# A change to a kernel

A Trainium2 kernel in Tile. Each change is traced through the code before it is run; then its result is given, and at the end why.

## The inputs

From the reference program:

~~~python
D_MODEL = 1024
BATCH = 1
SEQ = 256
DEPTH = 2
N_EVEN = (DEPTH + 1) // 2
N_ODD = DEPTH // 2
HEAD_DIM = 64
CONV_W = 3
A_W = D_MODEL // 2
B_W = D_MODEL - A_W
POOL_WINDOWS = (2, 4, 8, 16)
N_POOL = len(POOL_WINDOWS)
POOL_G = B_W // N_POOL
EV_IN_W = 3 * A_W + B_W
MIX_W = A_W + B_W
H_FOX = D_MODEL // (2 * HEAD_DIM)
H_MOBA = D_MODEL // (2 * HEAD_DIM)
H_ATT = H_FOX + H_MOBA
ATT_W = H_ATT * HEAD_DIM
OD_IN_W = 3 * ATT_W + H_FOX
ATTN_SCALE = HEAD_DIM ** -0.5
FOX_Q_BLOCK = 128
MOBA_BLOCK = 256
MOBA_TOPK = 3
MOBA_Q_CHUNK = 32
T5_BUCKETS = 32
T5_MAX_DIST = 128
FORGET_BIAS_INIT = 2.0
D_FF = 2816
RMS_EPS = 1e-6
DEPTH_2 = 1
N_SB_HEADS = 8
N_DIFF_HEADS = 4
N_DIFF_MAPS = 2 * N_DIFF_HEADS
SB_WIDTH = N_SB_HEADS * HEAD_DIM
DIFF_V_DIM = 2 * HEAD_DIM
DIFF_WIDTH = N_DIFF_HEADS * DIFF_V_DIM
DIFF_QK_WIDTH = N_DIFF_MAPS * HEAD_DIM
MIX_WIDTH = SB_WIDTH + DIFF_WIDTH
IN_PROJ_WIDTH = 3 * SB_WIDTH + 2 * DIFF_QK_WIDTH + DIFF_WIDTH
CONV_WIDTH = 3
PLE_DIM = 256
def setup_inputs(seed=0):
    out = dict(first_inputs(seed))
    for name, value in second_inputs(seed + 1).items():
        if name != "x":
            out[name + "_2"] = value
    return out
def setup_inputs(seed=0):
    import zlib
    import numpy as np
    out = dict(_drawn_inputs(seed))
    spreads = {}
    factors = {'ffn_conv_b': 5.917,
     'lambda_q1_2': 6.802,
     'lambda_k1_2': 5.757,
     'lambda_q2_2': 171.904,
     'g_subln_2': 2.678,
     'conv_b_2': 4.535,
     'g_ple_2': 24.791,
     'lambda_k2_2': 64.0}
    for name, (base, spread) in spreads.items():
        noise = np.random.default_rng([zlib.crc32(name.encode()), seed]).standard_normal(out[name].shape)
        drawn = base * np.exp(spread * noise) if base else spread * noise
        out[name] = jnp.asarray(drawn.astype(out[name].dtype))
    for name, factor in factors.items():
        out[name] = (out[name] * factor).astype(out[name].dtype)
    return out
~~~

## The kernel

This version passes the check below. Parts that the changes do not touch are left out, as marked.

~~~python
import math
from contextlib import ExitStack
import numpy as np
import concourse.bass as bass
import concourse.tile as tile
from concourse import mybir
from concourse._compat import with_exitstack
F32 = mybir.dt.float32
F32R = mybir.dt.float32r
AF = mybir.ActivationFunctionType
OP = mybir.AluOpType
PSUM = bass.MemoryType.PSUM
DRAM = bass.MemoryType.DRAM
P = 128
S = 256
D = 1024
KC = D // P
D_FF = 2816
NJ = D_FF // P
EPS = 1e-6
BIG = 1e30
VB = 344
LAMBDA_INIT = 0.8 - 0.6 * math.exp(-0.3 * 0)
LAG = 2
TAIL = 3
AHEAD = 5
RAW_BUFS = 4
W_BUFS = 8
WAVE = 4
WARM = 16
AFTER_FFN = [0, 2, 4, 6, 1, 3, 5, 7]
def ffn_order():
    steps = []
    held = NJ - TAIL - 2
    for j in range(NJ):
        steps.append(("in", j))
        if LAG <= j < held + LAG:
            steps.append(("out", j - LAG))
    return steps + [("out", j) for j in range(held, NJ)]
def unit_list():
    u = []
    def col(name, sel, c):
        u.append(("col", name, sel, c, 1024))
    def ffn(w_in, w_out, sel):
        for kind, j in ffn_order():
            if kind == "in":
                col(w_in, sel, j * P)
                col(w_in, sel, D_FF + j * P)
            else:
                u.append(("row", w_out, sel, j * P, 1024))
    for g in range(4):
        col("ev_w_in", 0, 1536 + g * P)
# ... lines 53 to 55 left out
    for n in range(KC):
        col("ev_w_out", 0, n * P)
    ffn("ffn_w_in", "ffn_w_out", 0)
    for b in (2, 0, 1):
        for k0, k1 in ((0, 3), (3, 6), (6, 8)):
# ... lines 61 to 84 left out
UNITS = unit_list()
def block_list():
    sizes = [1, 1, 1, 1]
    blocks, i = [], 0
    while i < len(UNITS):
        n = sizes[len(blocks)] if len(blocks) < len(sizes) else 2
        blocks.append(list(range(i, min(i + n, len(UNITS)))))
        i += n
    return blocks
BLOCKS = block_list()
def pack_weights(inp):
    out = np.empty(P * sum(u[4] for u in UNITS), np.float32)
    at = 0
# ... lines 98 to 116 left out
SMALL = {}
def small_layout():
    at = 0
    for name, n in (("g_mix0", 8), ("evc", 12), ("pscale", 4), ("g_mix1", 8), ("g_ffn0", 8), ("g_ffn1", 8),
                    ("g_fin1", 8), ("g_attn2", 8), ("g_ffn2", 8), ("g_ple2", 8), ("g_fin2", 8),
                    ("cw0", 66), ("cb0", 22), ("cw1", 66), ("cb1", 22), ("cw2", 132), ("cb2", 44), ("gsub", 1),
                    ("bf", 8), ("lam", 256)):
        SMALL[name] = (at, n)
        at += n
    return at
N_SMALL = small_layout()
def pack_small(inp):
    out = np.empty((P, N_SMALL), np.float32)
    def put(name, a):
        at, n = SMALL[name]
        out[:, at:at + n] = a
    def vec(a):
        return a.reshape(-1, P).T
    def conv(a):
        return a.reshape(3, -1, P).transpose(2, 1, 0).reshape(P, -1)
# ... lines 137 to 156 left out
CONST = {}
def const_layout():
    at = 0
    for name, n in (("ident", 128), ("triu", 128), ("trin", 128), ("cmask", 256), ("smask", 384), ("icnt", 64)):
        CONST[name] = (at, n)
        at += n
    return at
N_CONST = const_layout()
def bucket(d):
    if d < 16:
        return max(d, 0)
    return min(16 + int(math.log(d / 16) / math.log(128 / 16) * 16), 31)
def pack_const():
    out = np.zeros((P, N_CONST), np.float32)
    def put(name, a):
        at, n = CONST[name]
        out[:, at:at + n] = a
# ... lines 174 to 177 left out
    above = np.where(j <= i, 0.0, BIG)
# ... lines 179 to 184 left out
    for m in range(383):
        d = 255 - m
        if d >= 0:
            hot[bucket(d), m] = -1.0
        else:
            hot[32:40, m] = BIG
    return out, hot
@with_exitstack
def body(ctx: ExitStack, tc, x_t, p_t, wts, small, const, hot, poolw, rel, out):
    nc = tc.nc
    cp = ctx.enter_context(tc.tile_pool(name="consts", bufs=1))
    raw = ctx.enter_context(tc.tile_pool(name="raw", bufs=RAW_BUFS))
    wp = ctx.enter_context(tc.tile_pool(name="wp", bufs=W_BUFS))
    act = ctx.enter_context(tc.tile_pool(name="act", bufs=1))
    work = ctx.enter_context(tc.tile_pool(name="work", bufs=2))
    tiny = ctx.enter_context(tc.tile_pool(name="tiny", bufs=4))
    psum = ctx.enter_context(tc.tile_pool(name="psum", bufs=1, space=PSUM))
    dram = ctx.enter_context(tc.tile_pool(name="dram", bufs=1, space=DRAM))
    ctx.enter_context(tc.manual_schedule(engines={mybir.EngineType.PE}))
    V, A, T, G = nc.vector, nc.scalar, nc.tensor, nc.gpsimd
    def mm_bank():
        return psum.tile([P, 512], F32, name="mm", bufs=3)
    def acc_bank():
        return psum.tile([P, 512], F32, name="acc", bufs=4)
    def pv_bank():
        return psum.tile([P, 512], F32, name="pv", bufs=1)
    def chunk_tile(name, bufs):
        return work.tile([P, 384], F32, name=name, bufs=bufs)
    def l_tile():
        return chunk_tile("L", 4)
    def e_tile():
        return chunk_tile("E", 4)
    def m_tile():
        return chunk_tile("fm", 2)
    def y_tile():
        return work.tile([P, S], F32, name="fy", bufs=2)
    def pair_tile():
        return work.tile([P, 2, S], F32, name="ug", bufs=3)
    def halves(bank):
        return bank.rearrange("p (a s) -> p a s", a=2)
    ACT_ORDER = {mybir.EngineType.Activation}
    A.preload_act_table(AF.Silu)
    h = act.tile([P, KC, S], F32, name="h")
    sm = cp.tile([P, N_SMALL], F32, name="sm")
    cn = cp.tile([P, N_CONST], F32, name="cn")
    relt = cp.tile([32, 16], F32, name="relt")
    poolt = act.tile([P, 4 * P], F32, name="win", bufs=3)
    hotb = act.tile([P, 4 * P], F32, name="win", bufs=3)[:32, :384]
    hotm = act.tile([P, 4 * P], F32, name="win", bufs=3)[:8, :384]
    g0 = cp.tile([P, 8], F32, name="g0")
    nc.sync.dma_start(g0, small[:, 0:8])
    nc.sync.dma_start(h[:, 0:4], x_t[:, 0:4])
    def late_loads(stage):
        if stage == 0:
            nc.sync.dma_start(h[:, 4:8], x_t[:, 4:8])
        elif stage == 1:
            nc.sync.dma_start(sm, small)
            nc.sync.dma_start(cn, const)
        elif stage == 2:
            nc.sync.dma_start(poolt, poolw)
        else:
            nc.scalar.dma_start(hotb, hot[0:32])
            nc.scalar.dma_start(hotm, hot[32:40])
            nc.scalar.dma_start(relt, rel)
    def sv(name, i=None):
        at, m = SMALL[name]
        return sm[:, at:at + m] if i is None else sm[:, at + i:at + i + 1]
    def cv(name):
        at, m = CONST[name]
        return cn[:, at:at + m]
    ident = cv("ident")
    ones = cp.tile([P, P], F32, name="ones")
    V.memset(ones, 1.0)
    nones = cp.tile([P, P], F32, name="nones")
    V.memset(nones, -1.0)
    warm = pv_bank()
    for _ in range(WARM):
        T.matmul(warm[:, :P], ones, ones, start=True, stop=True)
    mh = cp.tile([P, 2], F32, name="mh")
    G.memset(mh, -0.5)
    state = {"unit": 0, "split": 0, "blk": 0, "at": 0, "held": None}
    rawt, split = {}, {}
    block_of = {i: b for b, blk in enumerate(BLOCKS) for i in blk}
    def load_block():
        b = state["blk"]
        n = sum(UNITS[i][4] for i in BLOCKS[b])
        t = raw.tile([P, 2 * 1032], F32, name="raw")
        cuts = (0, 512, n) if b == 0 else (0, n)
        for c0, c1 in zip(cuts, cuts[1:]):
            nc.sync.dma_start(t[:, c0:c1], bass.AP(tensor=wts.tensor, offset=wts.offset + state["at"] + c0,
                                                   ap=[[n, P], [1, c1 - c0]]))
        if b == 0:
            late_loads(0)
        elif b in (1, 4):
            late_loads((b + 2) // 3)
        at = 0
        for i in BLOCKS[b]:
            rawt[i] = t[:, at:at + UNITS[i][4]]
            at += UNITS[i][4]
        state["at"] += P * n
        state["blk"] += 1
    def split_unit():
# ... lines 287 to 292 left out
        hi = wp.tile([P, 1032], F32R, name="whi")
        lo = wp.tile([P, 1032], F32R, name="wlo")
        cuts = (0, 512, n) if i < 2 else (0, n)
        for c0, c1 in zip(cuts, cuts[1:]):
            if i == 0:
                V.tensor_copy(hi[:, c0:c1], r[:, c0:c1])
            else:
                A.copy(hi[:, c0:c1], r[:, c0:c1])
            V.tensor_tensor(lo[:, c0:c1], r[:, c0:c1], hi[:, c0:c1].bitcast(F32), op=OP.subtract)
        split[i] = (hi, lo)
    def take(kind, name):
        i = state["unit"]
        assert UNITS[i][0] == kind and UNITS[i][1] == name, (UNITS[i], kind, name)
        state["unit"] += 1
        first = i if state["held"] is None else state["held"]
        while state["split"] <= min(i + AHEAD, first + W_BUFS - 1, len(UNITS) - 1):
            split_unit()
        return split.pop(i)
    def take_group(kind, name, n, held=None):
        state["held"] = state["unit"] if held is None else held
        ws = [take(kind, name) for _ in range(n)]
        state["held"] = None
        return ws
    started = {}
    def mm3(ps, bank, ahi, alo, bhi, blo, last=False):
        for n, (a, b) in enumerate(((ahi, bhi), (ahi, blo), (alo, bhi))):
            first = id(bank) not in started
            started[id(bank)] = bank
            T.matmul(ps, a, b, start=first, stop=last and n == 2, skip_group_check=True)
    xhi = act.tile([P, KC, S], F32R, name="xhi")
    xlo = act.tile([P, KC, S], F32R, name="xlo")
    yhi = act.tile([P, KC, S], F32R, name="yhi")
    ylo = act.tile([P, KC, S], F32R, name="ylo")
    def put_x(c, g):
        A.activation(xhi[:, c], h[:, c], AF.Copy, scale=g[:, c:c + 1])
        V.scalar_tensor_tensor(xlo[:, c], h[:, c], g[:, c:c + 1], xhi[:, c].bitcast(F32), op0=OP.mult,
                               op1=OP.subtract)
    def put_y(c, src, tiles=None):
        a, b = tiles or (yhi[:, c], ylo[:, c])
        A.copy(a, src)
        V.tensor_tensor(b, src, a.bitcast(F32), op=OP.subtract)
    def square_sum(chunks, scale=None):
        s = work.tile([P, S], F32, name="ssum")
        for i, c in enumerate(chunks):
            q = s if i == 0 else work.tile([P, S], F32, name="sq")
            if scale is None:
                A.activation(q, h[:, c], AF.Square)
            else:
                A.activation(q, h[:, c], AF.Square, scale=scale[:, c:c + 1])
            if i:
                V.tensor_tensor(s, s, q, op=OP.add)
        return s
    def mean_cols(sums, size, eps=EPS):
        pn = pv_bank()
        for t in range(2):
            for i, s in enumerate(sums):
                T.matmul(pn[:, 2 * t:2 * t + 2], s[:, t * P:(t + 1) * P], ones[:, 0:2], start=i == 0,
                         stop=i == len(sums) - 1)
        m = tiny.tile([P, 2], F32, name="mcol")
        V.tensor_scalar(m, pn[:, 0:4:2], 1.0 / size, eps, op0=OP.mult, op1=OP.add)
        return m
    def rsqrt_cols(m):
        r = tiny.tile([P, 2], F32, name="rcol")
        G.tensor_tensor(r, m, mh, op=OP.pow)
        return r
    def rows_of(r, dst, neg=None):
        pr = pv_bank()
        for t in range(2):
            T.matmul(pr[:, t * P:(t + 1) * P], r[:, t:t + 1].to_broadcast([P, P]), ident, start=True, stop=True)
        if neg is not None:
            A.activation(neg, pr[:, :S], AF.Copy, scale=-0.125)
        A.copy(dst, pr[:, :S])
    def norm_cols(chunks):
        return rsqrt_cols(mean_cols([square_sum(chunks)], D))
    def row_tile():
        return work.tile([P, 2, S], F32, name="rrow", bufs=2)
    def project(name, n, bank, order=range(KC), by_unit=False, held=None, between=None):
        ws = take_group("col", name, n, held)
        last = order[-1]
        todo = [(k, i) for i in range(n) for k in order] if by_unit else [(k, i) for k in order for i in range(n)]
        for at, (k, i) in enumerate(todo):
            if between and at == len(todo) // 2:
                between()
            hi, lo = ws[i]
            mm3(bank[:, i * S:(i + 1) * S], bank, hi[:, k * P:(k + 1) * P], lo[:, k * P:(k + 1) * P],
                xhi[:, k], xlo[:, k], last=k == last)
    def shifted(dst, src, w, b=None):
        if b is None:
            A.activation(dst, src, AF.Copy, scale=w[:, 2:3])
        else:
            A.activation(dst, src, AF.Identity, scale=w[:, 2:3], bias=b)
        V.scalar_tensor_tensor(dst[:, 1:], src[:, :S - 1], w[:, 1:2], dst[:, 1:], op0=OP.mult, op1=OP.add)
        V.scalar_tensor_tensor(dst[:, 2:], src[:, :S - 2], w[:, 0:1], dst[:, 2:], op0=OP.mult, op1=OP.add)
    def finish(n, ps, g):
        V.tensor_tensor(h[:, n], ps, h[:, n], op=OP.add)
        if g is not None:
            put_x(n, g)
    class OutProject:
        def __init__(self, name, g, order):
            self.name, self.g, self.order = name, g, order
            self.banks, self.ws, self.at = None, None, 0
        def piece(self):
            if self.banks is None:
                self.banks = [mm_bank() for _ in range(WAVE // 2)]
                self.ws = take_group("col", self.name, WAVE)
            k = self.order[self.at]
            self.at += 1
            for n in range(WAVE):
                hi, lo = self.ws[n]
                b = self.banks[n // 2]
                mm3(b[:, (n % 2) * S:(n % 2 + 1) * S], b, hi[:, k * P:(k + 1) * P], lo[:, k * P:(k + 1) * P],
                    yhi[:, k], ylo[:, k], last=self.at == KC)
        def rest(self):
            while self.at < KC:
                self.piece()
            for n in range(WAVE):
                finish(n, self.banks[n // 2][:, (n % 2) * S:(n % 2 + 1) * S], self.g)
            for n in range(WAVE, KC):
                b = acc_bank()
                hi, lo = take("col", self.name)
                for k in range(KC):
                    mm3(b[:, :S], b, hi[:, k * P:(k + 1) * P], lo[:, k * P:(k + 1) * P], yhi[:, k], ylo[:, k],
                        last=k == KC - 1)
                finish(n, b[:, :S], self.g)
    def ffn(l, w_in, w_out, order, g, after_first=None):
        two = l == 2
        rr = row_tile()
        accs = [acc_bank() for _ in range(4)]
        banks, tail, r = {}, [], []
        def norm():
            r.append(norm_cols(order))
        def elementwise(j):
            bank = banks.pop(j)
            ug = pair_tile()
            V.tensor_tensor(ug, halves(bank), rr[:, 1:2].to_broadcast([P, 2, S]), op=OP.mult)
            a = l_tile()[:, :S]
            cw = sv(f"cw{l}")
            shifted(a, ug[:, 0], cw[:, 3 * j:3 * j + 3], sv(f"cb{l}", j))
            val = ug[:, 1]
            if two:
                val = e_tile()[:, :S]
                shifted(val, ug[:, 1], cw[:, 3 * (NJ + j):3 * (NJ + j) + 3], sv(f"cb{l}", NJ + j))
            z = m_tile()[:, :S]
            A.activation(z, a, AF.Gelu_apprx_tanh if two else AF.Silu)
            y = y_tile()
            V.tensor_tensor(y, z, val, op=OP.mult)
            put_y(j % KC, y)
        def product(j, w, n, last):
            bank = accs[n // 2]
            hi, lo = w
            mm3(bank[:, (n % 2) * S:(n % 2 + 1) * S], bank, hi[:, n * P:(n + 1) * P], lo[:, n * P:(n + 1) * P],
                yhi[:, j % KC], ylo[:, j % KC], last=last)
        for kind, j in ffn_order():
            if kind == "in":
                banks[j] = mm_bank()
                if j == 0:
                    project(w_in, 2, banks[j], order=order)
                    continue
                project(w_in, 2, banks[j], order=order, between=norm if j == 1 else None)
                if j == 1 and after_first:
                    after_first()
                if j == 1:
                    rows_of(r[0], rr[:, 1])
                    elementwise(0)
                elementwise(j)
            else:
                if j < NJ - TAIL:
                    w = take("row", w_out)
                    for n in range(KC):
                        product(j, w, n, False)
                elif not tail:
                    tail = list(zip(range(j, NJ), take_group("row", w_out, TAIL)))
        for n in AFTER_FFN:
            for j, w in tail:
                product(j, w, n, j == NJ - 1)
            finish(n, accs[n // 2][:, (n % 2) * S:(n % 2 + 1) * S], g)
    load_block()
    for c in range(KC):
        put_x(c, g0)
    rr = row_tile()
    banks = []
    for i in range(2):
        b = mm_bank()
        project("ev_w_in", 2, b, by_unit=i == 0)
        banks.append(b)
        if i == 0:
            r = norm_cols(range(KC))
        else:
            rows_of(r, rr[:, 1])
            late_loads(3)
    pooled = []
    def pool_inputs(g2):
        u2 = pair_tile()
        V.tensor_tensor(u2, halves(banks[g2]), rr[:, 1:2].to_broadcast([P, 2, S]), op=OP.mult)
        for i in range(2):
            gi = 2 * g2 + i
            w = 2 << gi
            u = cur = u2[:, i]
            step = 1
            while step < w:
                nxt = l_tile()[:, :S]
                A.copy(nxt[:, :step], cur[:, :step])
                V.tensor_tensor(nxt[:, step:], cur[:, step:], cur[:, :S - step], op=OP.add)
                cur = nxt
                step *= 2
            pp = chunk_tile("pt", 4)[:, :S]
            V.tensor_tensor(pp[:, :16], cur[:, :16], cv("icnt")[:, 16 * gi:16 * gi + 16], op=OP.mult)
            V.tensor_tensor(pp[:, :16], pp[:, :16], u[:, :16], op=OP.subtract)
            V.scalar_tensor_tensor(pp[:, 16:], cur[:, 16:], 1.0 / w, u[:, 16:], op0=OP.mult, op1=OP.subtract)
            pooled.append(pp)
    def pool_outputs(gi):
        pb = pv_bank()
        T.matmul(pb[:, :S], poolt[:, gi * P:(gi + 1) * P], pooled[gi], start=True, stop=True)
        y = y_tile()
        V.tensor_scalar(y, pb[:, :S], sv("pscale", gi), None, op0=OP.mult)
        put_y(4 + gi, y)
    def gated(c, b1, b2):
        cvt = pair_tile()
        V.tensor_tensor(cvt, halves(b1), rr[:, 1:2].to_broadcast([P, 2, S]), op=OP.mult)
        pr = m_tile()[:, :S]
        V.tensor_tensor(pr, cvt[:, 0], cvt[:, 1], op=OP.mult)
        a = l_tile()[:, :S]
        shifted(a, pr, sv("evc")[:, 3 * c:3 * c + 3])
        gb = e_tile()[:, :S]
        V.tensor_tensor(gb, b2[:, :S], rr[:, 1], op=OP.mult)
        y = y_tile()
        V.tensor_tensor(y, gb, a, op=OP.mult)
        put_y(c, y)
    pool_inputs(0)
    for c in range(4):
        b1, b2 = mm_bank(), acc_bank()
        project("ev_w_in", 2, b1)
        project("ev_w_in", 1, b2)
        if c == 0:
            pool_inputs(1)
        gated(c, b1, b2)
        if c >= 2:
            for gi in (2 * c - 4, 2 * c - 3):
                pool_outputs(gi)
    tables = dram.tile([2, 8, P, 384], F32, name="tables")
    for i in range(2):
        pb = pv_bank()
        T.matmul(pb[:8, :384], relt[:, 8 * i:8 * i + 8], hotb, start=True, stop=True)
        tb = work.tile([8, 384], F32, name="tb", bufs=1)
        V.tensor_tensor(tb, pb[:8, :384], hotm, op=OP.add)
        nc.scalar.dma_start(tables[i], tb[:, None, :].to_broadcast([8, P, 384]))
    def window_tile():
        return act.tile([P, 4 * P], F32, name="win", bufs=3).rearrange("p (a s) -> p a s", a=2)
    def window(i, c):
        t = window_tile()
        src = tables[i, 2 * c]
        nc.scalar.dma_start(t, bass.AP(tensor=src.tensor, offset=src.offset + 127,
                                       ap=[[383, P], [384 * P, 2], [1, S]]))
        return t
    OutProject("ev_w_out", sv("g_ffn0"), [0, 1, 2, 4, 5, 6, 7, 3]).rest()
    ffn(0, "ffn_w_in", "ffn_w_out", list(range(KC)), sv("g_mix1"))
    def values(name, blocks, width, units, order, after):
        for b in range(blocks):
            banks = [mm_bank() if b % 2 == 0 else acc_bank() for _ in range(2)]
            for k0, k1 in units:
                hi, lo = take("vcol", name)
                for k in range(k0, k1):
                    o = (k - k0) * width
                    for t in range(2):
                        mm3(banks[t][:, :width], banks[t], xhi[:, order[k], t * P:(t + 1) * P],
                            xlo[:, order[k], t * P:(t + 1) * P], hi[:, o:o + width], lo[:, o:o + width],
                            last=k == KC - 1)
            after(b, banks)
    class Chunk:
        due = (5, 12, 14)
        due_last = (5, 10, 13)
        def __init__(self, i, name, rr, v):
            self.i, self.name, self.rr, self.v = i, name, rr, v
        def half(self, i):
            if i == 0:
                self.bank = mm_bank()
            hi, lo = take("col", self.name)
            for k in range(KC):
                mm3(self.bank[:, i * S:(i + 1) * S], self.bank, hi[:, k * P:(k + 1) * P], lo[:, k * P:(k + 1) * P],
                    xhi[:, k], xlo[:, k], last=k == KC - 1)
            if i == 1:
                self.qk = pair_tile()
                V.tensor_tensor(self.qk, halves(self.bank), self.rr, op=OP.mult)
    def attend(chunks, out_project):
        n = len(chunks)
        todo = []
# ... lines 579 to 596 left out
    def logits(qk):
        pss = [acc_bank(), acc_bank()]
        for c0, c1, n in ((0, 128, 128), (128, 384, 256)):
            for a in range(2):
                sl = slice(64 * a, 64 * a + 64)
                T.matmul(pss[a][:, c0:c1], qk[sl, 0, c0:c0 + 128], qk[sl, 1, 0:n], start=True, stop=True)
        return pss
    def exps(ps, b0, b1):
        L = l_tile()
        mn = tiny.tile([P, 2], F32, name="mn", bufs=6)
        V.tensor_tensor_reduce(L[:, 0:128], ps[:, 0:128], b0, 1.0, 3e38, OP.add, OP.min, mn[:, 0:1])
        V.tensor_tensor_reduce(L[:, 128:384], ps[:, 128:384], b1, 1.0, 3e38, OP.add, OP.min, mn[:, 1:2])
        E = e_tile()
        den = tiny.tile([P, 2], F32, name="den", bufs=6)
        A.activation(E[:, 0:128], L[:, 0:128], AF.Exp, bias=mn[:, 0:1], scale=-1.0, accum_out=den[:, 0:1])
        A.activation(E[:, 128:384], L[:, 128:384], AF.Exp, bias=mn[:, 1:2], scale=-1.0, accum_out=den[:, 1:2])
        rd = tiny.tile([P, 2], F32, name="rd", bufs=6)
        V.reciprocal(rd, den)
        return E, rd
    def normalise(E, rd):
        V.tensor_scalar(E[:, 0:128], E[:, 0:128], rd[:, 0:1], None, op0=OP.mult)
        V.tensor_scalar(E[:, 128:384], E[:, 128:384], rd[:, 1:2], None, op0=OP.mult)
        return E
    def transposed(E):
        pt = acc_bank()
        for i in range(3):
            T.transpose(pt[:, i * P:(i + 1) * P], E[:, i * P:(i + 1) * P], ident)
        w = chunk_tile("pt", 4)
        A.copy(w, pt[:, :384])
        return w
    def weigh(pb, ws, v, c0, n):
        for cs, ks, t in (((0, 256), (0, 256), 0), ((128, 256), (256, 384), 1)):
            for a, w in enumerate(ws):
                T.matmul(pb[n * a:n * a + n, cs[0]:cs[1]], v[:, t, c0 + n * a:c0 + n * a + n], w[:, ks[0]:ks[1]],
                         start=t == 0, stop=t == 1, skip_group_check=True)
    v1 = act.tile([P, 2, D], F32, name="v")
    zf = tiny.tile([P, 2, 8], F32, name="zf", bufs=1)
    lf = tiny.tile([P, 2, 8], F32, name="lf", bufs=1)
    fq = tiny.tile([P, 2, 8], F32, name="fq", bufs=1)
    fscr = dram.tile([8, S], F32, name="fscr")
    rr = row_tile()
    got = {}
    def forget_rates():
        e = tiny.tile([P, 2, 8], F32, name="lfe", bufs=1)
        V.scalar_tensor_tensor(e, zf, -1.0, zf, op0=OP.mult, op1=OP.min)
        A.activation(e, e, AF.Exp)
        A.activation(e, e, AF.Ln, bias=1.0)
        V.scalar_tensor_tensor(lf, zf, 0.0, e, op0=OP.min, op1=OP.subtract)
    def forget_sums():
        triu = cv("triu")
        pb = pv_bank()
        T.matmul(pb[:8, 0:128], lf[:, 0], triu, start=True, stop=True)
        T.matmul(pb[:8, 128:256], lf[:, 1], triu, start=True, stop=False, skip_group_check=True)
        T.matmul(pb[:8, 128:256], lf[:, 0], ones, start=False, stop=True, skip_group_check=True)
        fr = work.tile([8, S], F32, name="tb", bufs=1)
        V.tensor_copy(fr, pb[:8, :256])
        nc.scalar.dma_start(fscr, fr)
        pc = pv_bank()
        T.matmul(pc[:, 0:8], triu, lf[:, 0], start=True, stop=True)
        T.matmul(pc[:, 8:16], triu, lf[:, 1], start=True, stop=False, skip_group_check=True)
        T.matmul(pc[:, 8:16], ones, lf[:, 0], start=False, stop=True, skip_group_check=True)
        V.tensor_copy(fq, pc[:, 0:16].rearrange("p (a s) -> p a s", a=2))
    def forget_rows(c):
        t = window_tile()
        src = fscr[2 * c]
        nc.scalar.dma_start(t, bass.AP(tensor=src.tensor, offset=src.offset, ap=[[0, P], [1, 2 * S]]))
        return t
    def after_values1(b, banks):
        at, n = ((2 * VB, D - 2 * VB), (0, VB), (VB, VB))[b]
        if b == 0:
            got["r"] = norm_cols(AFTER_FFN)
        r = got["r"]
        def evacuate():
            for t in range(2):
                A.activation(v1[:, t, at:at + n], banks[t][:, :n], AF.Copy, scale=r[:, t:t + 1])
        if b == 0:
            for t in range(2):
                V.scalar_tensor_tensor(zf[:, t], banks[t][:, n:n + 8], r[:, t:t + 1], sv("bf"), op0=OP.mult,
                                       op1=OP.add)
            with tc.manual_schedule(engines=ACT_ORDER):
                evacuate()
                A.preload_act_table_set("natural_log_exp_and_others")
                forget_rates()
            return
        evacuate()
        if b == 1:
            rows_of(r, rr[:, 1], rr[:, 0])
            forget_sums()
    values("od_w_in", 3, VB, ((0, 3), (3, 6), (6, 8)), list(range(KC)), after_values1)
    class Soft(Chunk):
        def __init__(self, *args):
            super().__init__(*args)
            self.steps = (self.scores, self.turn, self.mix)
            self.b = forget_rows(self.i) if self.i < 2 else None
        def scores(self):
            b = self.b or (forget_rows(self.i) if self.i < 4 else window(0, self.i - 4))
            self.E = []
            for a, ps in enumerate(logits(self.qk)):
# ... lines 695 to 703 left out
                else:
                    b0, b1 = b[:, a, 128:256], b[:, a]
                self.E.append(normalise(*exps(ps, b0, b1)))
        def turn(self):
            self.w = [transposed(E) for E in self.E]
        def mix(self):
            pb = pv_bank()
            weigh(pb, self.w, self.v, 2 * self.i * 64, 64)
            put_y(self.i, pb[:, :S])
    attend([Soft(i, "od_w_in", rr, v1) for i in range(8)], OutProject("od_w_out", sv("g_ffn1"), list(range(KC))))
    gfa = cp.tile([P, 8], F32, name="gfa")
    gs8 = cp.tile([P, 1], F32, name="gs8")
    nlam = cp.tile([P, 1], F32, name="nlam")
    def make_lambda():
        V.tensor_scalar(gs8, sv("gsub"), 1.0 - LAMBDA_INIT, None, op0=OP.mult)
        lm = sv("lam")
        ls = tiny.tile([P, 2], F32, name="ls", bufs=1)
        for i in range(2):
            lj = tiny.tile([P, 64], F32, name="lj", bufs=1)
            V.tensor_tensor(lj, lm[:, 128 * i:128 * i + 64], lm[:, 128 * i + 64:128 * i + 128], op=OP.mult)
            V.tensor_reduce(ls[:, i:i + 1], lj, mybir.AxisListType.X, OP.add)
        A.activation(ls, ls, AF.Exp)
        V.tensor_tensor(nlam, ls[:, 1:2], ls[:, 0:1], op=OP.subtract)
        V.tensor_scalar(nlam, nlam, LAMBDA_INIT, None, op0=OP.subtract)
    V.tensor_tensor(gfa, sv("g_fin1"), sv("g_attn2"), op=OP.mult)
    ffn(1, "ffn_w_in", "ffn_w_out", list(range(KC)), gfa)
    rr = row_tile()
    r1w = work.tile([P, S], F32, name="r1w", bufs=1)
    v2 = act.tile([P, 2, D], F32, name="v")
    def after_values2(b, banks):
        if b == 0:
            r1 = norm_cols(AFTER_FFN)
            m2 = mean_cols([square_sum(AFTER_FFN, sv("g_fin1"))], D, 0.0)
            q1 = tiny.tile([P, 2], F32, name="q1")
            V.tensor_tensor(q1, r1, r1, op=OP.mult)
            V.tensor_tensor(q1, q1, m2, op=OP.mult)
            V.tensor_scalar(q1, q1, EPS, None, op0=OP.add)
            r12 = tiny.tile([P, 2], F32, name="r12")
            V.tensor_tensor(r12, r1, rsqrt_cols(q1), op=OP.mult)
            got["r"], got["r1"] = r12, r1
        r = got["r"]
        at = 512 * (1 - b)
        with tc.manual_schedule(engines=ACT_ORDER):
            for t in range(2):
                A.activation(v2[:, t, at:at + 512], banks[t], AF.Copy, scale=r[:, t:t + 1])
            if b == 0:
                A.preload_act_table_set("natural_log_exp_and_others")
                make_lambda()
        if b == 1:
            rows_of(r, rr[:, 1], rr[:, 0])
    values("w_in_2", 2, 512, tuple((k, k + 2) for k in range(0, KC, 2)), list(range(KC)), after_values2)
    class Diff(Chunk):
        due = (5, 12, 14, 16, 18)
        def __init__(self, *args):
            super().__init__(*args)
            self.steps = (self.scores, self.turn, self.mix, self.norm, self.scale)
        def scores(self):
            if self.i == 0:
                rows_of(got["r1"], r1w)
            w = window(1, self.i)
            (E0, d0), (E1, d1) = [exps(ps, w[:, a, 128:256], w[:, a]) for a, ps in enumerate(logits(self.qk))]
            V.tensor_scalar(d1, d1, nlam, None, op0=OP.mult)
            normalise(E0, d0)
            for sl, t in ((slice(0, 128), 0), (slice(128, 384), 1)):
                V.scalar_tensor_tensor(E0[:, sl], E1[:, sl], d1[:, t:t + 1], E0[:, sl], op0=OP.mult, op1=OP.add)
            self.E = E0
        def turn(self):
            self.w = transposed(self.E)
        def mix(self):
            pb = pv_bank()
            weigh(pb, [self.w], self.v, 512 + self.i * P, P)
            self.o = y_tile()
            V.tensor_copy(self.o, pb[:, :S])
            self.q = work.tile([P, S], F32, name="sq")
            A.activation(self.q, self.o, AF.Square)
        def norm(self):
            self.r = rsqrt_cols(mean_cols([self.q], P))
        def scale(self):
            rw = m_tile()[:, :S]
            rows_of(self.r, rw)
            V.scalar_tensor_tensor(self.o, self.o, gs8, rw, op0=OP.mult, op1=OP.mult)
            put_y(4 + self.i, self.o)
            for c in (2 * self.i, 2 * self.i + 1):
                V.scalar_tensor_tensor(h[:, c], h[:, c], sv("g_fin1", c), r1w, op0=OP.mult, op1=OP.mult)
    class Stick(Chunk):
        def __init__(self, *args):
            super().__init__(*args)
            self.steps = (self.scores, self.between, self.mix)
        def scores(self):
# ... lines 793 to 802 left out
            for ps in pss:
# ... lines 804 to 813 left out
                self.nl.append(z)
        def between(self):
            self.w = []
            trin = cv("trin")
            for lb, nl in zip(self.lb, self.nl):
                ps = acc_bank()
                T.matmul(ps[:, 0:256], trin, nl[:, 0:256], start=True, stop=False, skip_group_check=True)
                T.matmul(ps[:, 128:256], nones, nl[:, 256:384], start=False, stop=True, skip_group_check=True)
                T.matmul(ps[:, 256:384], trin, nl[:, 256:384], start=False, stop=True, skip_group_check=True)
                V.tensor_tensor(lb, ps[:, :384], lb, op=OP.add)
                w = chunk_tile("pt", 4)
                A.activation(w, lb, AF.Exp)
                self.w.append(w)
        def mix(self):
            pb = pv_bank()
            weigh(pb, self.w, self.v, 2 * self.i * 64, 64)
            put_y(self.i, pb[:, :S])
    attend([Diff(i, "w_in_2", rr, v2) for i in range(4)] + [Stick(i, "w_in_2", rr, v2) for i in range(4)],
           OutProject("w_o_2", sv("g_ffn2"), [4, 5, 6, 7, 0, 1, 2, 3]))
    ph = act.tile([P, 4, S], F32R, name="v")
    phi, plo = ph[:, 0:2], ph[:, 2:4]
    def load_p():
        t = window_tile()
        nc.scalar.dma_start(t, p_t)
        for k in range(2):
            put_y(k, t[:, k], (phi[:, k], plo[:, k]))
    ffn(2, "w_up_2", "w_down_2", list(range(KC)), sv("g_ple2"), load_p)
    rr = row_tile()
    res = act.tile([P, 2, D], F32, tag="yhi")
    outs = [acc_bank() for _ in range(4)]
    banks = {}
    pw, r, s7 = None, None, None
    def gate(n):
        bank = banks.pop(n)
        z = l_tile()[:, :S]
        V.tensor_tensor(z, bank[:, :S], rr[:, 1], op=OP.mult)
        A.activation(z, z, AF.Sigmoid)
        V.tensor_tensor(z, bank[:, S:], z, op=OP.mult)
        finish(n, z, None)
    def turned(n):
        hg = y_tile()
        V.tensor_scalar(hg, h[:, n], sv("g_fin2", n), None, op0=OP.mult)
        for t in range(2):
            T.transpose(outs[2 * t + n // 4][:, (n % 4) * P:(n % 4 + 1) * P], hg[:, t * P:(t + 1) * P], ident)
    for n in range(KC):
        if n % 4 == 0:
            pw = take("proj", "w_ple_proj_2")
            held = state["unit"] - 1
        banks[n] = bank = mm_bank()
        for k in range(2):
            o = ((n % 4) * 2 + k) * P
            mm3(bank[:, S:2 * S], bank, pw[0][:, o:o + P], pw[1][:, o:o + P], phi[:, k], plo[:, k], last=k == 1)
        project("w_ple_gate_2", 1, bank, order=AFTER_FFN if n == 0 else range(KC), held=held)
        if n == 0:
            r = norm_cols(AFTER_FFN)
            continue
        if n == 2:
            rows_of(r, rr[:, 1])
            gate(0)
            gate(1)
        if n >= 2:
            gate(n)
        if n >= 4:
            turned(n - 4)
    for n in range(4, 7):
        turned(n)
    s = square_sum(range(7))
    q = work.tile([P, S], F32, name="sq")
    A.activation(q, h[:, 7], AF.Square)
    turned(7)
    r = rsqrt_cols(mean_cols([s, q], D))
    for b in range(2):
        for t in range(2):
            dst = res[:, t, 512 * b:512 * b + 512]
            if t == 0:
                A.activation(dst, outs[2 * t + b], AF.Copy, scale=r[:, t:t + 1])
            else:
                V.tensor_scalar(dst, outs[2 * t + b], r[:, t:t + 1], None, op0=OP.mult)
            nc.sync.dma_start(out[t * P:(t + 1) * P, 512 * b:512 * b + 512], dst)
def kernel(**inputs):
# ... lines 894 to 906 left out
    }
    nc = _bacc.Bacc("TRN2", target_bir_lowering=False, num_devices=1)
    args = [nc.dram_tensor(f"in_{k}_dram", a.shape, mybir.dt.from_np(a.dtype), kind="ExternalInput").ap()
            for k, a in arrays.items()]
    args.append(nc.dram_tensor("out_0_dram", (S, D), F32, kind="ExternalOutput").ap())
# ... lines 912 to 916 left out
~~~

## The check

Each version is built for the chip and then run in the instruction-level simulator with its race detector on. The run must end, and the outputs must be finite and agree with the reference within bounds. A version can fail by a data race, a semaphore race, a deadlock, NaN or inf, wrong values, a read of memory that it has not written, or a refusal by the build. The simulator fills memory that was never written with NaN and refuses most reads of bytes that still belong to an earlier tile. Tile gives a tile its slot at its first write; tiles of one tag take their slots in the order in which the code first writes them, while other ready work may be reordered; a deadlock over slots is found when the kernel is built.

## Change 1, to the kernel above

~~~diff
--- before.py
+++ after.py
@@ -21,9 +21,10 @@
 BIG = 1e30
 VB = 344
 LAMBDA_INIT = 0.8 - 0.6 * math.exp(-0.3 * 0)
-LAG = 2
+LAG = 3
+HELD = 3
 TAIL = 3
-AHEAD = 5
+AHEAD = 2
 RAW_BUFS = 4
 W_BUFS = 8
 WAVE = 4
@@ -31,7 +32,7 @@
 AFTER_FFN = [0, 2, 4, 6, 1, 3, 5, 7]
 def ffn_order():
     steps = []
-    held = NJ - TAIL - 2
+    held = NJ - TAIL - HELD
     for j in range(NJ):
         steps.append(("in", j))
         if LAG <= j < held + LAG:
@@ -203,11 +204,11 @@
     ctx.enter_context(tc.manual_schedule(engines={mybir.EngineType.PE}))
     V, A, T, G = nc.vector, nc.scalar, nc.tensor, nc.gpsimd
     def mm_bank():
-        return psum.tile([P, 512], F32, name="mm", bufs=3)
+        return psum.tile([P, 512], F32, name="mm", bufs=2)
     def acc_bank():
         return psum.tile([P, 512], F32, name="acc", bufs=4)
     def pv_bank():
-        return psum.tile([P, 512], F32, name="pv", bufs=1)
+        return psum.tile([P, 512], F32, name="pv", bufs=2)
     def chunk_tile(name, bufs):
         return work.tile([P, 384], F32, name=name, bufs=bufs)
     def l_tile():
@@ -331,17 +332,17 @@
         a, b = tiles or (yhi[:, c], ylo[:, c])
         A.copy(a, src)
         V.tensor_tensor(b, src, a.bitcast(F32), op=OP.subtract)
-    def square_sum(chunks, scale=None):
-        s = work.tile([P, S], F32, name="ssum")
-        for i, c in enumerate(chunks):
-            q = s if i == 0 else work.tile([P, S], F32, name="sq")
-            if scale is None:
-                A.activation(q, h[:, c], AF.Square)
-            else:
-                A.activation(q, h[:, c], AF.Square, scale=scale[:, c:c + 1])
-            if i:
-                V.tensor_tensor(s, s, q, op=OP.add)
-        return s
+    sums = {}
+    def add_square(c, key, first, scale=None):
+        if first:
+            sums[key] = work.tile([P, S], F32, name="ssum")
+        q = sums[key] if first else work.tile([P, S], F32, name="sq")
+        if scale is None:
+            A.activation(q, h[:, c], AF.Square)
+        else:
+            A.activation(q, h[:, c], AF.Square, scale=scale[:, c:c + 1])
+        if not first:
+            V.tensor_tensor(sums[key], sums[key], q, op=OP.add)
     def mean_cols(sums, size, eps=EPS):
         pn = pv_bank()
         for t in range(2):
@@ -362,8 +363,8 @@
         if neg is not None:
             A.activation(neg, pr[:, :S], AF.Copy, scale=-0.125)
         A.copy(dst, pr[:, :S])
-    def norm_cols(chunks):
-        return rsqrt_cols(mean_cols([square_sum(chunks)], D))
+    def norm_cols():
+        return rsqrt_cols(mean_cols([sums["h"]], D))
     def row_tile():
         return work.tile([P, 2, S], F32, name="rrow", bufs=2)
     def project(name, n, bank, order=range(KC), by_unit=False, held=None, between=None):
@@ -383,10 +384,13 @@
             A.activation(dst, src, AF.Identity, scale=w[:, 2:3], bias=b)
         V.scalar_tensor_tensor(dst[:, 1:], src[:, :S - 1], w[:, 1:2], dst[:, 1:], op0=OP.mult, op1=OP.add)
         V.scalar_tensor_tensor(dst[:, 2:], src[:, :S - 2], w[:, 0:1], dst[:, 2:], op0=OP.mult, op1=OP.add)
-    def finish(n, ps, g):
+    def finish(n, ps, g, first, extra=None):
         V.tensor_tensor(h[:, n], ps, h[:, n], op=OP.add)
         if g is not None:
             put_x(n, g)
+        add_square(n, "h", first)
+        if extra is not None:
+            add_square(n, "hg", first, extra)
     class OutProject:
         def __init__(self, name, g, order):
             self.name, self.g, self.order = name, g, order
@@ -406,21 +410,21 @@
             while self.at < KC:
                 self.piece()
             for n in range(WAVE):
-                finish(n, self.banks[n // 2][:, (n % 2) * S:(n % 2 + 1) * S], self.g)
+                finish(n, self.banks[n // 2][:, (n % 2) * S:(n % 2 + 1) * S], self.g, n == 0)
             for n in range(WAVE, KC):
                 b = acc_bank()
                 hi, lo = take("col", self.name)
                 for k in range(KC):
                     mm3(b[:, :S], b, hi[:, k * P:(k + 1) * P], lo[:, k * P:(k + 1) * P], yhi[:, k], ylo[:, k],
                         last=k == KC - 1)
-                finish(n, b[:, :S], self.g)
-    def ffn(l, w_in, w_out, order, g, after_first=None):
+                finish(n, b[:, :S], self.g, False)
+    def ffn(l, w_in, w_out, order, g, hooks={}, extra=None):
         two = l == 2
         rr = row_tile()
         accs = [acc_bank() for _ in range(4)]
         banks, tail, r = {}, [], []
         def norm():
-            r.append(norm_cols(order))
+            r.append(norm_cols())
         def elementwise(j):
             bank = banks.pop(j)
             ug = pair_tile()
@@ -449,8 +453,8 @@
                     project(w_in, 2, banks[j], order=order)
                     continue
                 project(w_in, 2, banks[j], order=order, between=norm if j == 1 else None)
-                if j == 1 and after_first:
-                    after_first()
+                if j in hooks:
+                    hooks[j]()
                 if j == 1:
                     rows_of(r[0], rr[:, 1])
                     elementwise(0)
@@ -465,10 +469,11 @@
         for n in AFTER_FFN:
             for j, w in tail:
                 product(j, w, n, j == NJ - 1)
-            finish(n, accs[n // 2][:, (n % 2) * S:(n % 2 + 1) * S], g)
+            finish(n, accs[n // 2][:, (n % 2) * S:(n % 2 + 1) * S], g, n == AFTER_FFN[0], extra)
     load_block()
     for c in range(KC):
         put_x(c, g0)
+        add_square(c, "h", c == 0)
     rr = row_tile()
     banks = []
     for i in range(2):
@@ -476,7 +481,7 @@
         project("ev_w_in", 2, b, by_unit=i == 0)
         banks.append(b)
         if i == 0:
-            r = norm_cols(range(KC))
+            r = norm_cols()
         else:
             rows_of(r, rr[:, 1])
             late_loads(3)
@@ -522,15 +527,16 @@
     for c in range(4):
         b1, b2 = mm_bank(), acc_bank()
         project("ev_w_in", 2, b1)
+        if c >= 2:
+            pool_outputs(c - 2)
         project("ev_w_in", 1, b2)
         if c == 0:
             pool_inputs(1)
         gated(c, b1, b2)
-        if c >= 2:
-            for gi in (2 * c - 4, 2 * c - 3):
-                pool_outputs(gi)
+        if c == 3:
+            pool_outputs(2)
     tables = dram.tile([2, 8, P, 384], F32, name="tables")
-    for i in range(2):
+    def make_table(i):
         pb = pv_bank()
         T.matmul(pb[:8, :384], relt[:, 8 * i:8 * i + 8], hotb, start=True, stop=True)
         tb = work.tile([8, 384], F32, name="tb", bufs=1)
@@ -544,8 +550,12 @@
         nc.scalar.dma_start(t, bass.AP(tensor=src.tensor, offset=src.offset + 127,
                                        ap=[[383, P], [384 * P, 2], [1, S]]))
         return t
-    OutProject("ev_w_out", sv("g_ffn0"), [0, 1, 2, 4, 5, 6, 7, 3]).rest()
-    ffn(0, "ffn_w_in", "ffn_w_out", list(range(KC)), sv("g_mix1"))
+    first = OutProject("ev_w_out", sv("g_ffn0"), [0, 1, 4, 5, 2, 6, 7, 3])
+    first.piece()
+    first.piece()
+    pool_outputs(3)
+    first.rest()
+    ffn(0, "ffn_w_in", "ffn_w_out", list(range(KC)), sv("g_mix1"), {4: lambda: make_table(0), 6: lambda: make_table(1)})
     def values(name, blocks, width, units, order, after):
         for b in range(blocks):
             banks = [mm_bank() if b % 2 == 0 else acc_bank() for _ in range(2)]
@@ -664,7 +674,7 @@
     def after_values1(b, banks):
         at, n = ((2 * VB, D - 2 * VB), (0, VB), (VB, VB))[b]
         if b == 0:
-            got["r"] = norm_cols(AFTER_FFN)
+            got["r"] = norm_cols()
         r = got["r"]
         def evacuate():
             for t in range(2):
@@ -726,14 +736,14 @@
         V.tensor_tensor(nlam, ls[:, 1:2], ls[:, 0:1], op=OP.subtract)
         V.tensor_scalar(nlam, nlam, LAMBDA_INIT, None, op0=OP.subtract)
     V.tensor_tensor(gfa, sv("g_fin1"), sv("g_attn2"), op=OP.mult)
-    ffn(1, "ffn_w_in", "ffn_w_out", list(range(KC)), gfa)
+    ffn(1, "ffn_w_in", "ffn_w_out", list(range(KC)), gfa, extra=sv("g_fin1"))
     rr = row_tile()
     r1w = work.tile([P, S], F32, name="r1w", bufs=1)
     v2 = act.tile([P, 2, D], F32, name="v")
     def after_values2(b, banks):
         if b == 0:
-            r1 = norm_cols(AFTER_FFN)
-            m2 = mean_cols([square_sum(AFTER_FFN, sv("g_fin1"))], D, 0.0)
+            r1 = norm_cols()
+            m2 = mean_cols([sums["hg"]], D, 0.0)
             q1 = tiny.tile([P, 2], F32, name="q1")
             V.tensor_tensor(q1, r1, r1, op=OP.mult)
             V.tensor_tensor(q1, q1, m2, op=OP.mult)
@@ -837,7 +847,7 @@
         nc.scalar.dma_start(t, p_t)
         for k in range(2):
             put_y(k, t[:, k], (phi[:, k], plo[:, k]))
-    ffn(2, "w_up_2", "w_down_2", list(range(KC)), sv("g_ple2"), load_p)
+    ffn(2, "w_up_2", "w_down_2", list(range(KC)), sv("g_ple2"), {12: load_p})
     rr = row_tile()
     res = act.tile([P, 2, D], F32, tag="yhi")
     outs = [acc_bank() for _ in range(4)]
@@ -849,7 +859,10 @@
         V.tensor_tensor(z, bank[:, :S], rr[:, 1], op=OP.mult)
         A.activation(z, z, AF.Sigmoid)
         V.tensor_tensor(z, bank[:, S:], z, op=OP.mult)
-        finish(n, z, None)
+        if n < KC - 1:
+            finish(n, z, None, n == 0)
+        else:
+            V.tensor_tensor(h[:, n], z, h[:, n], op=OP.add)
     def turned(n):
         hg = y_tile()
         V.tensor_scalar(hg, h[:, n], sv("g_fin2", n), None, op0=OP.mult)
@@ -865,7 +878,7 @@
             mm3(bank[:, S:2 * S], bank, pw[0][:, o:o + P], pw[1][:, o:o + P], phi[:, k], plo[:, k], last=k == 1)
         project("w_ple_gate_2", 1, bank, order=AFTER_FFN if n == 0 else range(KC), held=held)
         if n == 0:
-            r = norm_cols(AFTER_FFN)
+            r = norm_cols()
             continue
         if n == 2:
             rows_of(r, rr[:, 1])
@@ -877,11 +890,10 @@
             turned(n - 4)
     for n in range(4, 7):
         turned(n)
-    s = square_sum(range(7))
     q = work.tile([P, S], F32, name="sq")
     A.activation(q, h[:, 7], AF.Square)
     turned(7)
-    r = rsqrt_cols(mean_cols([s, q], D))
+    r = rsqrt_cols(mean_cols([sums["h"], q], D))
     for b in range(2):
         for t in range(2):
             dst = res[:, t, 512 * b:512 * b + 512]
~~~

### Trace

1. Hunks in the diff's order.
 - Constants: `LAG` 2 to 3, new `HELD = 3`, `AHEAD` 5 to 2. `ffn_order` uses `HELD`, so `held` goes from 17 to 16.
 - PSUM pools: tag `mm` 3 to 2 slots, tag `pv` 1 to 2.
 - `square_sum` becomes `add_square`, with a dict `sums` keyed "h" and "hg" (tags `ssum`, `sq`).
 - `norm_cols()` loses its argument and reads `sums["h"]`.
 - `finish` gains `first` and `extra` and accumulates squares; its callers follow.
 - `ffn` takes `hooks` by `j` in place of `after_first`.
 - The opening loop calls `add_square`.
 - `pool_outputs` calls move to c=2 and c=3, and the fourth to after two `piece` calls; the order of `ev_w_out` pieces changes.
 - The table loop becomes `make_table`, run at j=4 and j=6 of the first ffn.
 - `after_values1` and `after_values2` use the stored sums.
 - `load_p` moves to j=12.
 - `gate` calls `finish` for n<7 and adds directly for n=7. The end uses `sums["h"]`.

2. PSUM total. Each `[P, 512]` F32 tile is 2048 bytes, one bank. 2 + 4 + 2 = 8 banks, which is all the Trainium skill's PSUM page gives per partition. The space fits; what remains is who holds the two `mm` slots at each place.

3. ffn order. With `held` = 22-3-3 = 16, outs 0..15 follow ins 3..18, and outs 16..21 come at the end. `yhi` is a ring of 8 by `j % KC`. At j=0..7 the slots fill; at j=8, slot 0 is rewritten, and out 0 was issued after in 3. At j=21, slot 5 is rewritten over j=13, whose out came after in 16. The held six, 16..21, occupy slots 0..5, all distinct. Outs 16, 17, 18 take one row each, then 19 takes the group of `TAIL` = 3. `unit_list` calls the same `ffn_order`, so kinds agree here.

4. Weights. `take` splits up to `min(i + AHEAD, first + W_BUFS - 1, ...)`, which is at least i, so `split.pop(i)` always finds its entry. A group of four has first..first+3 live, and splitting reaches at most first+5, within 8 slots. The body of `split_unit` is partly left out, so raw loading is not traced there.

5. Could the opening starve on `mm`? Trips i=0 and i=1 fill both slots. `pool_inputs(0)` reads the first bank before the c loop, with `rr` made by `rows_of` after the second projection and ahead of c=0 in PE order. c=0 takes that slot; `pool_inputs(1)` frees the second for c=1; `gated(0)` frees c=2's, and so on. `first.piece()` wants both, freed by `gated(2)` and `gated(3)`, neither of which needs a later PE instruction: `V.tensor_tensor(cvt, halves(b1), ...)`.

6. Is chunk 7 of `yhi` written before it is read? The order is `[0, 1, 4, 5, 2, 6, 7, 3]`. Two pieces read 0 and 1, then `pool_outputs(3)` writes 7, and piece seven reads it. Chunks 4 and 5 come from c=2 and c=3, chunk 6 from `if c == 3: pool_outputs(2)`. Every chunk has its writer first. The four `pt` tiles match four slots.

7. Square sums. The opening sets `first` at c=0; `OutProject.rest` at n=0; `ffn` at `AFTER_FFN[0]` = 0; `gate` at n=0. Each `norm_cols()` therefore reads a sum over eight finished chunks. In ffn 1 the keys "h" and "hg" hold two `ssum` tiles, matching `work`'s `bufs=2`; the earlier "h" sum was read at j=1 of that ffn. At the end "h" covers n=0..6 and `q` covers 7, so nothing is double counted.

8. Hooks. `make_table(0)` and `make_table(1)` run in ffn 0, before any `window`. `hotb` and `hotm` hold `win` slots until then; the first `forget_rows` comes later, in the `Soft` constructors. `load_p` at j=12 writes `phi` and `plo` before the final loop reads them. `ph` shares tag `v` with `v2`, whose last reads belong to the earlier `attend`.

9. ffn and `mm`. j=0 and j=1 hold both slots. PE order is project 0, project 1 with the norm matmuls in its middle, `rows_of`, then project 2. `elementwise(0)` needs `rr[:, 1]`, made by `rows_of`, which stands before project 2. So project 2 can wait for slot 0 and receive it: two slots suffice here. `values` takes two `mm` tiles at even b, evacuated by `after`. The schedule inside `attend` is left out, so `mm` use there cannot be followed.

10. Does the final loop hold more than two `mm` tiles?
 - n=0: `banks[0] = mm_bank()`, projection, `norm_cols()`, `continue`. Slot 0 is held.
 - n=1: `banks[1]`, projection. Neither `if n == 2` nor `if n >= 2` holds, so no gate runs. Slot 1 is held.
 - n=2: `banks[n] = bank = mm_bank()` and `mm3(bank[:, S:2 * S], ...)` write a third tile. Only afterwards come `rows_of(r, rr[:, 1])`, `gate(0)`, `gate(1)`.

 The third tile needs the slot of `banks[0]`, released after `gate(0)` has read it with `V.tensor_tensor(z, bank[:, :S], rr[:, 1], ...)` and `V.tensor_tensor(z, bank[:, S:], z, ...)`. That gate needs this `rr`, a fresh `row_tile()` whose `[:, 1]` half is written only by the n=2 `rows_of`.

11. Can `rows_of` overtake? Its `T.matmul(pr..., ident, ...)` is a PE instruction, and `tc.manual_schedule(engines={mybir.EngineType.PE})` fixes PE to code order. It stands behind the `mm3` calls into bank 2. The extra `pv` slot does not move it. The cycle is: matmul into bank 2 waits for release of bank 0; release waits for `gate(0)`; `gate(0)` waits for `rr`; `rr` waits for a PE matmul behind bank 2's. With three `mm` slots, bank 2 had its own slot and the cycle was absent.

12. Weighing. The cycle in step 11 rests only on printed lines, holds on every schedule the PE order permits, and is met when slots are assigned at build, before any simulated value. No earlier refusal turned up: banks total exactly eight and the new names are bound before use. The forecast is a deadlock over the `mm` slots in the final gate loop.

Verdict before the run: it deadlocks (chance of passing: 3 in 100).

### Result

The version deadlocked.

~~~text
DeadlockException: Deadlock detected!
Tile mm_10948 (needed by I-10949, InstMatmult from kernel.py::322) is waiting for a slot of tag 'mm' (without tag= or offset=, a tile's tag is its name) of pool 'psum' (bufs=2); all of that tag's slots are held by mm_10869, mm_10913.
If the tiles on a line above must be live at the same time, raise bufs= for their tag or give some of them another tag.
  line 924, in kernel: with tile.TileContext(nc) as tc:
~~~

## Trying a fix

Steps 10 and 11 found this fault: `mm_10948` is bank 2 of the final gate loop, `mm_10869` and `mm_10913` are banks 0 and 1, and `bufs=2` is the new `mm` count. The repair must put `rows_of` and `gate(0)` before bank 2's first matmul.

~~~diff
--- before.py
+++ after.py
@@ -881,10 +881,8 @@
             r = norm_cols()
             continue
-        if n == 2:
+        if n == 1:
             rows_of(r, rr[:, 1])
             gate(0)
-            gate(1)
-        if n >= 2:
-            gate(n)
+        gate(n)
         if n >= 4:
             turned(n - 4)
~~~

After project 1, `rows_of` needs only `r` and a `pv` slot, so `gate(0)` frees bank 0 ahead of bank 2. Each later bank n waits for `gate(n - 2)`, whose inputs precede it in PE order. `norm_cols()` still reads "h" before `gate(0)` restarts it, and squares keep their order. No space is added. The refusal came this late, so earlier `mm` use likely fits; a race or wrong value hidden until now remains possible. Chance of passing: 88 in 100.

The patched version passed the check.

The pass confirms the cure: bank 0 can be released before bank 2's first matmul. It also bears out that `attend` orders with two `mm` slots, which its left-out lines do not let a reader follow. The patch changes one order on PE: `rows_of` no longer has project 2 ahead of it. "The repair must put" is too strong: step 11 notes that a third `mm` slot also breaks the cycle, though another tag would have to give up a bank, since step 2 counts all eight in use.

## Why change 1 failed

The deciding rule, that a tile waits at its first write for a free slot of its tag, is given with the check and shows in the message; the fixed PE order comes from `tc.manual_schedule`. Before the change `bufs=3` protected these lines: n=2 had its own slot, so its matmuls never waited for a gate and PE went on to `rows_of`.

On a chip. The build stops while the instructions are being ordered, so no program exists and nothing reaches a chip.

The trace in hindsight. The forecast was right, and steps 10 and 11 decided it. Recounted: 2 + 4 + 2 is 8 banks; `held` is 22 - 3 - 3 = 16; outs 0 to 15 follow ins 3 to 18; the held six use slots 0 to 5. Step 4 left the body of `split_unit` open and step 9 the schedule inside `attend`; neither was guessed at. The patched version leaves the lines of steps 6 to 8 as they were, and its pass agrees with them for the simulated inputs.

To carry over. When a change lowers `bufs` of a tag, count how many of its tiles are written before the first is released. Where that exceeds the slots, check whether the release needs, directly or through others, an instruction that cannot run before the waiting tile's first write. A fixed order on one engine, as on PE here, is one way for that to happen.
